# A change to a kernel

A Trainium2 kernel in raw Bass. Each change is traced through the code before it is run; then its result is given, and at the end why.

## The inputs

From the reference program:

~~~python
D_MODEL = 1024
BATCH = 1
SEQ = 1024
DEPTH = 1
DEC_BATCH = 8
DEC_SEQ = 1
PAST_LEN = 8192
PAGE_SIZE = 128
N_META = 16
MIX_WIDTH = D_MODEL
CONV_CH = MIX_WIDTH // 2
CONV_WIDTH = 3
RET_HEADS = 4
QK_DIM = (MIX_WIDTH // 2) // RET_HEADS
V_DIM = (MIX_WIDTH // 2) // RET_HEADS
RET_WIDTH = RET_HEADS * V_DIM
CHUNK = 128
D_FF = 4 * D_MODEL
ROPE_BASE = 10000.0
EPS = 1e-6
IN_WIDTHS = (CONV_CH, CONV_CH, CONV_CH, RET_HEADS * QK_DIM, RET_HEADS * QK_DIM, RET_WIDTH, RET_WIDTH)
IN_TOTAL = sum(IN_WIDTHS)
SPLITS = tuple(int(s) for s in np.cumsum(IN_WIDTHS)[:-1])
kernel_name = "hymba_conv_retention_decode_step"
_drawn_inputs = setup_inputs
def setup_inputs(seed: int = 0) -> dict:
    key = jax.random.key(seed)
    ks = jax.random.split(key, 16)
    f32 = jnp.float32
    return {
        "x_prompt": jax.random.normal(ks[0], (BATCH, SEQ, D_MODEL), f32),
        "x_sample": jax.random.normal(ks[1], (DEC_BATCH, DEC_SEQ, D_MODEL), f32),
        "cache_conv": jax.random.normal(ks[2], (DEPTH, DEC_BATCH, CONV_WIDTH - 1, CONV_CH), f32),
        "state_ret": 0.5 * jax.random.normal(ks[3], (DEPTH, DEC_BATCH, RET_HEADS, QK_DIM, V_DIM), f32),
        "meta_tokens": jax.random.normal(ks[4], (N_META, D_MODEL), f32),
        "norm_mix": 1.0 + 0.02 * jax.random.normal(ks[5], (DEPTH, D_MODEL), f32),
        "w_in": jax.random.normal(ks[6], (DEPTH, D_MODEL, IN_TOTAL), f32) * D_MODEL ** -0.5,
        "conv_w": jax.random.normal(ks[7], (DEPTH, CONV_WIDTH, CONV_CH), f32) * CONV_WIDTH ** -0.5,
        "w_out": jax.random.normal(ks[8], (DEPTH, MIX_WIDTH, D_MODEL), f32) * MIX_WIDTH ** -0.5,
        "norm_mlp": 1.0 + 0.02 * jax.random.normal(ks[9], (DEPTH, D_MODEL), f32),
        "w_up": jax.random.normal(ks[10], (DEPTH, D_MODEL, D_FF), f32) * D_MODEL ** -0.5,
        "w_down": jax.random.normal(ks[11], (DEPTH, D_FF, D_MODEL), f32) * D_FF ** -0.5,
        "norm_final": 1.0 + 0.02 * jax.random.normal(ks[12], (D_MODEL,), f32),
    }
def setup_inputs(seed=0):
    import zlib
    import numpy as np
    out = dict(_drawn_inputs(seed))
    spreads = {}
    factors = {'norm_mlp': 3.573, 'norm_final': 2.859}
    for name, (base, spread) in spreads.items():
        noise = np.random.default_rng([zlib.crc32(name.encode()), seed]).standard_normal(out[name].shape)
        drawn = base * np.exp(spread * noise) if base else spread * noise
        out[name] = __import__('jax').numpy.asarray(drawn.astype(out[name].dtype))
    for name, factor in factors.items():
        out[name] = (out[name] * factor).astype(out[name].dtype)
    return out
~~~

## The kernel

This version passes the check below. Parts that the changes do not touch are left out, as marked.

~~~python
from contextlib import ExitStack
import concourse.bass as bass
import numpy as np
from concourse import mybir
from concourse.alu_op_type import AluOpType as ALU
F32 = mybir.dt.float32
F32R = mybir.dt.float32r
ACT = mybir.ActivationFunctionType
P = 128
D = 1024
META = 16
SEQ = 1024
SAMPLES = 8
# ... lines 14 to 18 left out
KT = D // P
PROMPT = META + SEQ
COLS = PROMPT + SAMPLES
XT = -(-COLS // P)
LAST = COLS - (XT - 1) * P
CHUNKS = XT - 1
SQ = 32
# ... lines 26 to 29 left out
CH = D // 2
# ... lines 31 to 41 left out
HALF = (COLS - META) // 2
TQ = HALF // 2
SEQ_OUT = [(n, l) for n in range(KT) for l in ((0, 1) if n < 4 else (1, 0))]
GROUPS = len(SEQ_OUT)
# ... lines 46 to 48 left out
BANK = (0, 1, 0, 1, 2, 1, 2)
STARTS = (True, True, False, False, True, False, False)
# ... lines 51 to 68 left out
    c0 = META + HALF * half
# ... lines 70 to 82 left out
AHEAD = {}
for _wi in range(5, NW):
    for _i in range(7):
        AHEAD.setdefault(max((3300 + 650 * (_wi - 5) + 55 * _i) // 100, 7 * (_wi - 2) + _i), []).append((_wi, _i))
# ... lines 87 to 93 stand in the diff
EARLY_F, LATE_F = (0, 1, 2, 4, 5, 6), (3, 7)
Y_FREE = {4: 1, 5: 1, 6: 1, 7: 1, 8: 3}
SUM_T, A_T, B_T, C_T, D_T = (7, 10), 8, 11, 12, 13
def dn_cols(ts):
# ... lines 98 to 108 left out
def program(nc, io):
    ctx = ExitStack()
    with ctx:
# ... lines 112 to 119 left out
        def sem(name):
            return ctx.enter_context(nc.semaphore(name))
# ... lines 122 to 140 left out
        OP = 4 * 4 * HALF
# ... lines 142 to 166 left out
        S = at("S", [P], F32, region(512))
# ... lines 168 to 172 left out
        ones = at("ones", [P], F32, region(512))
# ... lines 174 to 188 left out
        o_smp, sq_smp, std_smp, r_smp = (at(n, [SAMPLES], F32, smp + 32 * i) for i, n in enumerate(("o_smp", "sq_smp", "std_smp", "r_smp")))
# ... lines 190 to 207 left out
        up_s = [at(f"up_s{i}", [512], F32, p) for i, p in enumerate((S_NEXT, o2 + 12288, O_END, o2 + 12288 + 2176))]
# ... lines 209 to 223 left out
        FREE = [mid_place(0, j, lo) for j in range(7) for lo in range(2)]
# ... lines 225 to 236 left out
        sq_sum = at("sq_sum", [2, LW], F32, w + OP + 4096)
        sq_last = at("sq_last", [4, LW], F32, FREE[8])
# ... lines 239 to 244 left out
        def late_rows(n, first):
            (r0, l0), (r1, l1) = ACC[n][first], ACC[n][first + 1]
            o0, o1 = (COLS * r + META + HALF * l + EDGE[1] for r, l in ((r0, l0), (r1, l1)))
# ... lines 248 to 251 left out
        def acc(n, which):
            row, half = ACC[n][which]
# ... lines 254 to 262 left out
        pair = [ctx.enter_context(nc.psum_tensor(f"pair{i}", [P, 2, 512], F32)) for i in range(4)]
        bank = [pair[i // 2][:, i % 2, :] for i in range(8)]
        MAIN = bank[0:3]
        O_B, SC_B, KT_B, S_B, SMP_B = bank[3:8]
        XT_B = [(bank[3], bank[4]), (bank[5], bank[6])]
# ... lines 268 to 273 left out
        y_stored = [sem(f"y_stored{i}") for i in range(4)]
# ... lines 275 to 279 left out
        w_gained, w_high, w_ready = sem("w_gained"), sem("w_high"), sem("w_ready")
        main_done, main_read = sem("main_done"), sem("main_read")
        rot_added, q_ready, u_ready, gate_ready = sem("rot_added"), sem("q_ready"), sem("u_ready"), sem("gate_ready")
        conv_done = sem("conv_done")
# ... lines 284 to 290 stand in the diff
        yhi_done, ylo_done = sem("yhi_done"), sem("ylo_done")
        ctail_done, ctailT_done, crows_ready = sem("ctail_done"), sem("ctailT_done"), sem("crows_ready")
        xs_done, h_done, hsq_done, ssq_done = sem("xs_done"), sem("h_done"), sem("hsq_done"), sem("ssq_done")
        sum_done, std2_done, r_moved, rstd2_done = sem("sum_done"), sem("std2_done"), sem("r_moved"), sem("rstd2_done")
# ... lines 295 to 301 left out
        c22_saved, c21_saved = [sem(f"c22_saved{i}") for i in range(2)], [sem(f"c21_saved{i}") for i in range(2)]
        dn_in, dn_sums, dn_high, dn_ready = [sem("dn_in0"), sem("dn_in1")], sem("dn_sums"), sem("dn_high"), sem("dn_ready")
        dn_done, dn_read, a1_copied = sem("dn_done"), sem("dn_read"), sem("a1_copied")
        mid_in, mid_high, mid_ready = [sem(f"mid_in{j}") for j in range(7)], sem("mid_high"), sem("mid_ready")
# ... lines 306 to 312 stand in the diff
        def wait_alone(engine, semaphore, value):
            engine.wait_ge(semaphore, value)
            engine.sem_inc(passed, 1)
        w_in_t = io["w_in"][0].rearrange("(k p) n -> p k n", p=P)
        w_out_t = io["w_out"][0].rearrange("(k p) n -> p k n", p=P)
        w_up_t = io["w_up"][0].rearrange("(k p) n -> p k n", p=P)
        w_down_t = io["w_down"][0].rearrange("(k p) n -> p k n", p=P)
        xp, xs, meta = io["x_prompt"][0], io["x_sample"], io["meta_tokens"]
# ... lines 321 to 330 left out
        SUM_B = bank[1]
# ... lines 332 to 338 left out
        def _(sp):
# ... lines 340 to 345 left out
            def load_x(i):
# ... lines 347 to 351 left out
                if i == 0:
                    sp.dma_start(x_raw[:, s, 0:CH], xp[0:P, 0:CH]).then_inc(x_half, 16)
                    sp.dma_start(ident[:, :], io["ident"]).then_inc(ident_in, 16)
# ... lines 355 to 368 left out
            sp.dma_start(prm_raw[GMLP:GMLP + KT, :], io["norm_mlp"].rearrange("l (k p) -> (l k) p", p=P)).then_inc(prm_in, 16)
            sp.dma_start(prm_raw[CW:CW + 12, :], io["conv_w"].rearrange("l r (c p) -> (l r c) p", p=P)).then_inc(prm_in, 16)
            sp.dma_start(prm_raw[CACHE:PROWS, :], io["cache_conv"].rearrange("l b r (c p) -> (l b r c) p", p=P)).then_inc(prm_in, 16)
# ... lines 372 to 379 left out
            sp.dma_start(cosr[:, :], io["cos_t"]).then_inc(tab_in, 16)
            sp.dma_start(sinr[:, :], io["sin_t"]).then_inc(tab_in, 16)
            sp.dma_start(mask[:, :, :], io["mask_t"]).then_inc(tab_in, 16)
            sp.dma_start(dec[:, :, :], io["dec_t"]).then_inc(tab_in, 16)
            sp.dma_start(hsc[:, :, :], io["hsc_t"]).then_inc(tab_in, 16)
            sp.dma_start(io["new_conv_sample"][0, :, 0, :], io["cache_conv"][0, :, 1, :]).then_inc(conv_out, 16)
# ... lines 386 to 455 left out
            def store_row(q, j):
                which = (0, 6, 2).index(j)
                sp.wait_ge(mid_set, 4 * q + which + 1)
                sp.dma_start(m_dram[q, :, j, :], hid_half(j, 0)).then_inc((first_saved, c22_saved, c21_saved)[which][q % 2], 16)
# ... lines 460 to 485 left out
            def load_h(n, i):
                which = (1, 0, 3, 2)[i]
                f, l = n + 4 * (which // 2), which % 2
# ... lines 489 to 540 left out
            sp.dma_start(gain_f[:, :], io["norm_final"].unsqueeze(0).to_broadcast([P, D])).then_inc(norm_in, 16)
            for i, (l, c0, c1) in enumerate(FINAL):
# ... lines 543 to 545 left out
                r0 = HALF * (l or 0) + c0
                if l is None:
                    for half in range(2):
                        r0 = HALF * half + c0
                        sp.dma_start(io["y_prompt"][0, r0:r0 + n, :], y[n * half:n * half + n, :]).then_inc(y_stored[i % 4], 16)
                elif i == FIRST_LATE:
                    for part in range(2):
                        sp.wait_ge(f_ready, FIRST_LATE + part + 1)
                        sp.dma_start(io["y_prompt"][0, r0:r0 + n, CH * part:CH * part + CH], y[0:n, CH * part:CH * part + CH]).then_inc(y_stored[i % 4], 16)
                elif i == len(FINAL) - 1:
                    sp.wait_ge(f_ready, FIRST_LATE + 5)
                    sp.dma_start(io["y_prompt"][0, r0:r0 + n, 0:CH], y[0:n, 0:CH]).then_inc(y_stored[i % 4], 16)
                else:
# ... lines 559 to 568 stand in the diff
            sp.wait_ge(S_out, 16 * HEADS + 16)
        @block.gpsimd
        def _(pool):
            g = nc.gpsimd
            def gain(slot, loaded, gtile, ktiles=KT, k0=0):
# ... lines 574 to 576 left out
                g.tensor_tensor(wt, wt, gb, ALU.mult).then_inc(w_gained, 1)
# ... lines 578 to 586 left out
            def head(h, last):
                for n in range(INUNITS):
# ... lines 589 to 592 left out
                    if n < 2:
                        for t in range(NT):
# ... lines 595 to 598 left out
                            g.tensor_tensor(dst[:, a0:a1], rot1[:, s, 0:a1 - a0], rot2[:, s, 0:a1 - a0], ALU.add).then_inc(rot_added, 1)
# ... lines 600 to 616 left out
            def residual(n):
                g.tensor_tensor(hid[:, n, META:COLS], x_hi[:, n, META:COLS], x_lo[:, n, META:COLS], ALU.add).then_inc(xs_done, 1)
            def up_sum(u, i):
# ... lines 620 to 632 left out
                if i == 0:
                    g.tensor_tensor(sums[0][:, :], a21, a22, ALU.add).then_inc(up_sums, 1)
# ... lines 635 to 655 left out
            def down_sum(wi):
# ... lines 657 to 664 left out
                g.tensor_tensor(dn_s[0][:, :, :], a21, a22, ALU.add).then_inc(dn_sums, 1)
# ... lines 666 to 679 left out
            def close(q):
                b, n, ts = DN[q]
                c0, c1 = dn_cols(ts)
                for which, seen in ((2, 1), (1, 2), (3, 5)):
                    if which == 3 and q >= NW:
                        add_squares(q - NW)
                    pool.wait_ge(dn_read, 7 * q + (seen if q >= NW else 7))
                    c = acc(n, which)[:, c0:c1]
                    g.tensor_tensor(c, c, a1[:, n, c0:c1], ALU.add).then_inc(closed, 1)
                if q == ND - 1:
                    add_last()
            def add_squares(n):
                for pair_ in ((1,) if n == 0 else (0, 1)):
                    m = 2 * n + pair_
                    pool.wait_ge(hsq_done, GROUPS + m + 1)
                    if m > 1:
                        pool.wait_ge(ssq_done, GROUPS - 2 + m - 1)
                    g.tensor_tensor(sq_sum[:, :, :], sq_sum[:, :, :], sq_part[(m + 1) % 2][:, :, :], ALU.add).then_inc(ssq_done, 1)
            def add_last():
                pool.wait_ge(hsq_done, GROUPS + 7)
                pool.wait_ge(ssq_done, GROUPS - 2 + 5)
                g.tensor_tensor(sq_sum[:, 0, :], sq_sum[:, 0, :], sq_last[:, 0, :], ALU.add).then_inc(ssq_done, 1)
            def gather(n):
                for which in range(4):
                    l = which % 2
                    g.tensor_copy(rest_f[:, n + 4 * (which // 2), 4 * l:4 * l + 4], acc(n, which)[:, 2 * P:EDGE[1]]).then_inc(gathered, 1)
# ... lines 706 to 711 left out
            pool.wait_ge(d_half, 1)
            g.tensor_tensor(y_out[0][:, CH:D], y_out[0][:, CH:D], gain_f[:, CH:D], ALU.mult).then_inc(d_half, 1)
        @block.scalar
        def _(act):
            s = nc.scalar
            def high(slot, dst_slot, used, dst=w_hi):
                if used is not None:
                    act.wait_ge(main_done, used)
                s.activation(dst[:, dst_slot, :], w_raw[:, slot, :], ACT.Copy).then_inc(w_high, 1)
            act.dma_start(prm_raw[GMIX:GMIX + KT, :], io["norm_mix"].rearrange("l (k p) -> (l k) p", p=P)).then_inc(norm_in, 16)
            act.sem_inc(state_out, 16)
            act.sem_inc(S_out, 16)
            def x_high(i, halves=(0, 1)):
# ... lines 725 to 729 left out
                for hf in halves:
                    act.wait_ge(xT_done, 2 * min(i, BLK[0]) + hf + 1)
                    src = XT_B[i % 2][hf][:, :].rearrange("p (k c) -> p k c", c=P)[:, :, 0:rows_of(i)]
                    if i == XT - 1:
                        s.activation(x_end[:, 4 * hf:4 * hf + 4, 0:LAST], src, ACT.Copy)
                        s.activation(x_end[:, 4 * hf:4 * hf + 4, LAST:32], src[:, :, 0:32 - LAST], ACT.Copy)
                        for c0, c1, r0 in ENDS:
                            ins = s.activation(x_hi[:, 4 * hf:4 * hf + 4, c0:c1], src[:, :, r0:r0 + c1 - c0], ACT.Copy)
                    else:
                        ins = s.activation(x_hi[:, 4 * hf:4 * hf + 4, c0:c1], src, ACT.Copy)
                    ins.then_inc(xhi_done, 1)
            for i in range(XT):
# ... lines 742 to 759 left out
                act.wait_ge(x_in[i % 3], 16 * (i // 3 + 1) + 16 * (i == XT - 1))
                s.activation(q_dec[0:rows, 0:D], x_raw[0:rows, i % 3, :], ACT.Square, accum_out=ssq_x[0:rows, i:i + 1]).then_inc(ssqx_done, 1)
                act.wait_ge(ssqx_done, i + 1)
# ... lines 763 to 768 stand in the diff
            act.wait_ge(prm_ready, 3)
# ... lines 770 to 777 stand in the diff
            act.dma_start(io["v_smp"], v[META:LAST, XT - 1, :]).then_inc(vs_out, 16)
            def retention(h, step):
                if step > 0:
                    c = step - 1
# ... lines 782 to 795 left out
            def y_high(parts, l):
                c0, c1 = cols(l)
                for k0, k1 in parts:
                    ins = s.activation(y_hi[:, k0:k1, l, :], y_raw[:, k0:k1, c0:c1], ACT.Copy)
                ins.then_inc(yhi_done, 1)
            def head(h, last):
                for n in range(INUNITS):
                    if n + 1 < INUNITS or not last:
                        act.wait_ge(w_gained, INUNITS * h + n + 2)
                    else:
                        act.wait_ge(raw_in[0], 16 * (LOADS_OUT[0] + 1))
                    high((n + 1) % 3 if n + 1 < INUNITS else 0, (n + 1) % 2, G_HEAD * h + (G_IN + NT * n))
                    for t in range(NT):
# ... lines 809 to 821 left out
                        if j == 11:
                            act.wait_ge(state_new, h + 1)
                            act.dma_start(io["new_ret_sample"][0, :, bass.ds(h, 1), :, :].rearrange("b h d e -> d (b h) e"), state[:, :, :]).then_inc(state_out, 16)
                        if j == 12:
                            s.activation(std_o[:, 0:CHUNKS], ms_o[:, 0:CHUNKS], ACT.Sqrt, scale=1.0 / DK, bias=eps).then_inc(std_ready, 1)
                            act.wait_ge(S_ready, 9 * h + 9)
                            act.dma_start(io["new_ret_prompt"][0, 0, bass.ds(h, 1), :, :].rearrange("h d e -> (h d) e"), S[:, :]).then_inc(S_out, 16)
# ... lines 829 to 840 left out
                if last:
                    for l in range(2):
                        y_high(Y_PARTS[0], l)
                        if l == 0:
                            act.wait_ge(y_ready, 2 * h + 4)
# ... lines 846 to 854 left out
            act.dma_start(io["new_conv_prompt"][0, 0, :, :], c_rows[0:2, :]).then_inc(conv_out, 16)
            act.dma_start(io["new_conv_sample"][0, :, 1, :], c_rows[2:2 + SAMPLES, :]).then_inc(conv_out, 16)
            def square(gi):
# ... lines 858 to 861 left out
                if gi > 2:
                    act.wait_ge(ssq_done, gi - 2)
                s.activation(ssq_h[:, l, :] if n == 0 else h_sq[:, :], hid_half(n, l), ACT.Square).then_inc(hsq_done, 1)
# ... lines 865 to 886 left out
            def std_rows(t):
                act.wait_ge(sum_done, t + 1)
                if t == 1:
                    act.wait_ge(ssq_done, GROUPS - 2)
                for l in range(2):
                    ins = s.activation(std_row[t][0:1, l, :], pair[3][SQ * l:SQ * l + 1, l, 0:TQ], ACT.Sqrt, scale=1.0 / D, bias=eps[SQ * l:SQ * l + 1, :])
                ins.then_inc(std2_done, 1)
# ... lines 894 to 908 left out
            for gi in range(GROUPS):
                n, l = SEQ_OUT[gi]
                if gi % 2 == 0 and n + 1 < KT:
                    act.wait_ge(raw_in[(n + 1) % 2], 16 * (LOADS_OUT[(n + 1) % 2] + (n + 1) // 2 + 1))
                    high((n + 1) % 2, (n + 1) % 2, G_OUT + 3 * n)
# ... lines 914 to 925 left out
            def down_split(wi, i):
                n = dn_slot(wi)
                if wi == 0:
                    act.wait_ge(up_done, 7 * LASTU + i // 2 + 1)
                elif wi < 5:
                    act.wait_ge(dn_done, 7 * (wi - 1) + i + 1)
                elif wi == 5:
                    act.wait_ge(dn_read, 7 * 4)
                elif n < 2:
                    act.wait_ge(dn_done, 7 * (wi - 2) + i + 1)
                else:
                    act.wait_ge(dn_done, 7 * (NW - 4))
                if i in (0, 2, 5):
                    act.wait_ge(dn_in[wi % 2], 64 * (wi // 2 + 1))
                    src = dn_raw[wi % 2][:, 2 * A_OP[i][0] + A_OP[i][1], :, :]
                else:
                    act.wait_ge(dn_sums, 4 * wi + A_OP[i] + 1)
                    src = dn_s[A_OP[i]][:, :, :]
                s.activation(dn_hi[n][i][:, :, :], src, ACT.Copy).then_inc(dn_high, 1)
# ... lines 945 to 949 left out
            def squared(q, which):
                act.wait_ge(up_scaled, 4 * q + which + 1)
                x = (hid_half(0, 0), hid_half(6, 0), hid_half(2, 0), hid_half(3, 1))[which]
# ... lines 953 to 957 left out
            for q in range(UNITS):
                for i in range(7):
# ... lines 960 to 978 left out
                        s.activation(hid_half(0, 0).rearrange("p (t c) -> p t c", c=TQ), pair[0][:, :, 0:TQ], ACT.Copy).then_inc(x_copied, 1)
                    if q and i == 2:
                        squared(q, 0)
                    if q < LASTU:
# ... lines 983 to 991 stand in the diff
                        squared(0, 0)
                        squared(0, 1)
                    if q == 0 and i < 2:
# ... lines 995 to 998 left out
            for q, (b, n, ts) in enumerate(DN):
                for i in range(7):
# ... lines 1001 to 1007 left out
                    if q < 4:
                        down_split(q + 1, i)
                    else:
                        for wi, j in AHEAD.get(7 * q + i, ()):
                            down_split(wi, j)
                    if q == 0 and i == 6:
                        squared(LASTU, 3)
            def piece_squares(n):
                act.wait_ge(closed, 3 if n == 0 else 12 + 3 * n)
                act.wait_ge(dn_read, 7 * (NW - 3 if n == 0 else NW + n))
                for half in range(2):
                    m = 2 * n + half
                    if m > 2:
                        act.wait_ge(ssq_done, GROUPS - 2 + m - 2)
                    to = sq_part[(m + 1) % 2] if m else sq_sum
                    for src, rows in late_rows(n, 2 * half):
                        ins = s.activation(to[:, rows, :], src, ACT.Square)
                    ins.then_inc(hsq_done, 1)
            def last_square(at_):
                which = LAST_ORDER[at_]
                if which:
                    act.wait_ge(closed, 18 + (2, 1, 3).index(which) + 1)
                act.wait_ge(dn_read, 7 * (ND - 1) + LAST_READ[at_])
                s.activation(sq_last[:, which, :], acc(3, which)[:, EDGE[1]:EDGE[2]], ACT.Square).then_inc(hsq_done, 1)
            def late_std(j):
                act.wait_ge(fT_done, SUM_T[j])
                s.activation(std_l[:, 2 * j:2 * j + 2], SUM_B[:, 2 * j:2 * j + 2], ACT.Sqrt, scale=1.0 / D, bias=eps).then_inc(fstd_done, 1)
            piece_squares(0)
            for i in range(REST + 1):
# ... lines 1037 to 1040 left out
                    piece_squares(2)
                act.wait_ge(fT_done, i + 1)
                s.activation(sq_f[0:rows, :, :], final_bank(i)[0:rows, :, :], ACT.Square, accum_out=ssq_f[0:rows, i % 2:i % 2 + 1]).then_inc(fsq_done, 1)
                act.wait_ge(fsq_done, i + 1)
# ... lines 1045 to 1054 stand in the diff
            act.wait_ge(frstd_done, FIRST_LATE + 2)
            act.wait_ge(fT_done, D_T)
            act.wait_ge(y_stored[0], 16 * Y_FREE[END])
            s.activation(y_out[0][:, CH:D], final_bank(END)[:, 1, :], ACT.Copy, scale=rstd_l[:, 3:4]).then_inc(d_half, 1)
            act.wait_ge(d_half, 2)
            act.dma_start(io["y_prompt"][0, HALF * l + c0:HALF * l + c1, CH:D], y_out[0][0:c1 - c0, CH:D]).then_inc(y_stored[0], 16)
        @block.vector
        def _(dve):
# ... lines 1063 to 1066 left out
            dve.sem_inc(y_ready, 2)
            d.memset(eps, EPS).then_inc(const_set, 1)
            d.memset(ones[:, :], 1.0).then_inc(const_set, 1)
            d.memset(rstd_x[:, XT - 1:XT], 0.0).then_inc(const_set, 1)
            def read_v(i):
# ... lines 1072 to 1075 left out
                if i == XT - 1:
                    d.tensor_copy(vt[0:rows, :], MAIN[i % 3][32:32 + rows, :]).then_inc(pack_ready, 1)
                    dve.wait_ge(pack_ready, 3)
                    d.tensor_tensor(vt[0:rows, :], src, vt[0:rows, :], ALU.add).then_inc(pack_ready, 1)
# ... lines 1080 to 1089 left out
            for g in range(4):
# ... lines 1091 to 1095 left out
                else:
                    d.tensor_tensor(fold, fold, rows, ALU.add)
                    d.tensor_tensor(pick, pick, some, ALU.add).then_inc(const_set, 1)
                dve.wait_ge(const_set, 4 + g)
            def x_low(i, halves=(0, 1)):
# ... lines 1101 to 1105 left out
                for hf in halves:
                    dve.wait_ge(xhi_done, 2 * i + hf + 1)
                    src = XT_B[i % 2][hf][:, :].rearrange("p (k c) -> p k c", c=P)[:, :, 0:rows_of(i)]
                    if i == XT - 1:
                        d.tensor_tensor(x_end[:, 4 * hf:4 * hf + 4, 32:32 + LAST], src, x_end[:, 4 * hf:4 * hf + 4, 0:LAST], ALU.subtract).then_inc(pack_ready, 1)
                        for c0, c1, r0 in ENDS:
                            ins = d.tensor_tensor(x_lo[:, 4 * hf:4 * hf + 4, c0:c1], src[:, :, r0:r0 + c1 - c0], x_hi[:, 4 * hf:4 * hf + 4, c0:c1], ALU.subtract)
                    else:
                        ins = d.tensor_tensor(x_lo[:, 4 * hf:4 * hf + 4, c0:c1], src, x_hi[:, 4 * hf:4 * hf + 4, c0:c1], ALU.subtract)
                    ins.then_inc(xlo_done, 1)
# ... lines 1116 to 1143 left out
            def retention(h, step):
# ... lines 1145 to 1148 left out
                elif step > 0:
                    dve.wait_ge(Sinc_done, 9 * h + step + 1)
                    dve.wait_ge(S_ready, 9 * h + step)
                    d.scalar_tensor_tensor(out=S[:, :], in0=S[:, :], scalar=hsc[:, bass.ds(h, 1), GAMP:GAMP + 1].rearrange("p a b -> p (a b)"),
                                           in1=S_B[:, 0:P], op0=ALU.mult, op1=ALU.add).then_inc(S_ready, 1)
# ... lines 1154 to 1464 left out
            def final_norm(i, part=None):
                rows, j = final_rows(i), i % 2
                if part in (None, 0, 2):
                    dve.wait_ge(fstd_done, i + 1)
# ... lines 1469 to 1472 left out
                    if i >= 4:
                        dve.wait_ge(y_stored[i % 4], 16 * Y_FREE[i])
# ... lines 1475 to 1478 left out
                elif part < 2:
                    f0, f1 = CH * part, CH * part + CH
                    ins = d.scalar_tensor_tensor(out=y_out[i % 4][0:rows, f0:f1], in0=final_bank(i)[0:rows, part, :], scalar=rstd_f[0:rows, j:j + 1],
                                                 in1=gain_f[0:rows, f0:f1], op0=ALU.mult, op1=ALU.mult)
                    if part or i == len(FINAL) - 1:
                        ins.then_inc(f_ready, 1)
            def late_norm(i, turned_, part=None):
                dve.wait_ge(fT_done, turned_)
                if part != 1:
                    dve.wait_ge(y_stored[i % 4], 16 * Y_FREE[i])
                h0, h1 = (0, 2) if part is None else (part, part + 1)
                j = i - FIRST_LATE
# ... lines 1491 to 1493 left out
            def late_rstd(j):
                dve.wait_ge(fstd_done, FIRST_LATE + j + 1)
                d.reciprocal(rstd_l[:, 2 * j:2 * j + 2], std_l[:, 2 * j:2 * j + 2]).then_inc(frstd_done, 1)
                dve.wait_ge(frstd_done, FIRST_LATE + j + 1)
            for q, (b, n, ts) in enumerate(DN):
# ... lines 1499 to 1501 left out
                for p, i in enumerate(SPREAD if len(ts) == 1 else IN_TURN):
# ... lines 1503 to 1523 left out
                    elif b == 0 and i in (1, 2, 3, 5):
                        k = (1, 2, 3, 5).index(i)
                        dve.wait_ge(h_back[k], 16 * n + 16)
                        d.tensor_tensor(to, src, split(h_in[:, k, :]), ALU.add).then_inc(dn_read, 1)
                    else:
# ... lines 1529 to 1534 left out
                        d.tensor_tensor(to, src, to, ALU.add).then_inc(dn_read, 1)
# ... lines 1536 to 1540 left out
                        mid_sum(LASTU, i)
                    if b < BLOCKS - 1:
                        for half in range(2):
                            if 7 * n + i - half in MID_LOW[b > 0]:
# ... lines 1545 to 1550 stand in the diff
            late_rstd(1)
            late_norm(FIRST_LATE + 1, B_T)
            late_norm(FIRST_LATE + 2, C_T)
            late_norm(FIRST_LATE + 3, D_T, 0)
        @block.tensor
        def _(pe):
            m_ = nc.tensor
            def three(out, pairs, waits=None, middle=None):
                for i, (sh, sl, mh, ml) in enumerate(pairs):
                    if waits and i in waits:
                        pe.wait_ge(*waits[i])
                    m_.matmul(out, sh, mh, start=i == 0, stop=False)
                    m_.matmul(out, sh, ml, start=False, stop=False)
                    ins = m_.matmul(out, sl, mh, start=False, stop=i == len(pairs) - 1)
                    if middle and i == len(pairs) // 2 - 1:
                        middle()
                return ins
            def transposes(i, ks=range(KT)):
# ... lines 1569 to 1573 left out
                for k in ks:
# ... lines 1575 to 1578 left out
                    ins = m_.transpose(XT_B[i % 2][k // 4][:, P * (k % 4):P * (k % 4) + rows], x_raw[0:rows, i % 3, P * k:P * k + P], ident[0:rows, 0:rows])
                    if k % 4 == 3:
                        ins.then_inc(xT_done, 1)
            def v_rows(i):
# ... lines 1583 to 1587 left out
                if i == XT - 1:
                    pe.wait_ge(pack_ready, 2)
                    for k in range(KT):
                        m_.matmul(MAIN[i % 3][0:56, :], x_end[:, k, :], wv_hi[:, k, :], start=k == 0, stop=False, skip_group_check=True)
                    for k in range(KT):
                        ins = m_.matmul(MAIN[i % 3][0:LAST, :], x_end[:, k, 0:LAST], wv_lo[:, k, :], start=False, stop=k == KT - 1, skip_group_check=True)
                    ins.then_inc(main_done, 1)
                    return
                out = MAIN[i % 3][:, :]
                if i == 0:
                    for k in range(KT):
                        if k == 1:
                            transposes(0, range(4, KT))
                        if k == KT - 2:
                            pe.wait_ge(prm_in, 48)
                            m_.transpose(SMP_B[:, 0:PROWS], prm_raw[0:PROWS, :], ident[0:PROWS, 0:PROWS]).then_inc(prm_t, 1)
# ... lines 1604 to 1606 left out
                        m_.matmul(out, x_hi[:, k, c0:c1], wv_hi[:, k, :], start=k == 0, stop=False)
                        m_.matmul(out, x_lo[:, k, c0:c1], wv_hi[:, k, :], start=False, stop=False)
                        if k:
                            pe.wait_ge(w_ready, k)
                            m_.matmul(out, x_hi[:, k - 1, c0:c1], wv_lo[:, k - 1, :], start=False, stop=False)
                    pe.wait_ge(w_ready, KT)
                else:
                    for k in range(KT):
                        m_.matmul(out, x_hi[:, k, c0:c1], wv_hi[:, k, :], start=k == 0, stop=False)
                        m_.matmul(out, x_lo[:, k, c0:c1], wv_hi[:, k, :], start=False, stop=False)
                        if k < KT - 1:
                            m_.matmul(out, x_hi[:, k, c0:c1], wv_lo[:, k, :], start=False, stop=False)
                m_.matmul(out, x_hi[:, KT - 1, c0:c1], wv_lo[:, KT - 1, :], start=False, stop=True).then_inc(main_done, 1)
            def keep_warm(n):
                for _ in range(n):
                    m_.matmul(MAIN[2][:, 0:P], ones[:, :], ones[:, :], start=True, stop=True)
# ... lines 1623 to 1627 left out
            m_.transpose(SMP_B[:, 0:KT], prm_raw[0:KT, :], ident[0:KT, 0:KT]).then_inc(prm_t, 1)
            keep_warm(WARM[1])
            for i in range(XT):
# ... lines 1631 to 1633 left out
                if i == XT - 2:
                    pe.wait_ge(rstdx_done, XT)
                    m_.transpose(SMP_B[0:XT, 0:P], rstd_x, ident[:, :]).then_inc(prm_t, 1)
# ... lines 1637 to 1639 left out
            def retention(h, step):
                if step == 0:
                    pe.wait_ge(ktok_ready, 2 * h + 1)
                    wait_alone(pe, vtail_ready, h + 1)
                    m_.matmul(S_B[:, 0:P], k_meta[:, :], v_tail[:, :], start=True, stop=True).then_inc(Sinc_done, 1)
# ... lines 1645 to 1663 left out
            def head(h, last):
                for n in range(INUNITS):
                    pe.wait_ge(w_ready, INUNITS * h + (U_IN + n + 1))
                    for t in range(NT):
# ... lines 1668 to 1674 left out
                        if j == 15:
                            def middle():
                                pe.wait_ge(smp_read, 2 * h + 1)
                                m_.matmul(SMP_B[:, SAMPLES:2 * SAMPLES], ones[:, :], sq_smp[:, :], start=True, stop=True).then_inc(smp_done, 1)
# ... lines 1679 to 1681 left out
                        if j == 12:
                            pe.wait_ge(state_new, h + 1)
                            pe.wait_ge(rot_added, 6 * h + 6)
                            for g in range(4):
                                ins = m_.matmul(KT_B[SQ * g:SQ * g + SQ, 0:2 * P], q_rot[:, COLS - SQ:COLS], state[:, 2 * g:2 * g + 2, :].rearrange("p b e -> p (b e)"), start=True, stop=True)
                            ins.then_inc(smp_done, 1)
                        if j == 14:
                            pe.wait_ge(masked, 9 * h + 9)
                            m_.matmul(SMP_B[:, 0:SAMPLES], o_ext[:, :], fold, start=True, stop=True).then_inc(smp_done, 1)
# ... lines 1691 to 1695 left out
            for h in range(HEADS):
                ins = m_.transpose(SMP_B[0:2 + SAMPLES, P * h:P * h + P], c_tail[:, h, :], ident[:, :])
            ins.then_inc(ctailT_done, 1)
            def out_tile(j):
# ... lines 1700 to 1706 left out
                elif j < 6:
                    pe.wait_ge(y_ready, 2 * HEADS + 2)
# ... lines 1709 to 1711 left out
                for idx, k in enumerate(K_ORDER):
# ... lines 1713 to 1716 left out
                    m_.matmul(to, sh, mh, start=idx == 0, stop=False)
                    m_.matmul(to, sh, ml, start=False, stop=False)
                    ins = m_.matmul(to, sl, mh, start=False, stop=idx == KT - 1)
                ins.then_inc(main_done, 1)
            def row_sums(t):
                pe.wait_ge(ssq_done, GROUPS - 2)
# ... lines 1723 to 1725 left out
                for l in range(2):
                    ins = m_.matmul(pair[3][SQ * l:SQ * l + SQ, l, 0:TQ], ones[:, 0:SQ], ssq_h[:, l, TQ * t:TQ * t + TQ], start=True, stop=True)
                ins.then_inc(sum_done, 1)
            for j in range(TILES):
                out_tile(j)
            def product(to, shs, sls, mhs, mls, i):
                last = len(mhs) - 1
                more = not STARTS[i]
                for k in range(len(mhs)):
                    m_.matmul(to, shs[k], mhs[k], start=STARTS[i] and k == 0, stop=False, skip_group_check=more)
                    m_.matmul(to, shs[k], mls[k], start=False, stop=False, skip_group_check=more)
                    ins = m_.matmul(to, sls[k], mhs[k], start=False, stop=k == last, skip_group_check=more)
                return ins
            for q in range(UNITS):
                for i in range(7):
# ... lines 1741 to 1762 left out
                    for t in range(2):
                        ins = product(pair[BANK[i]][:, t, 0:TQ], [up_hi[i][:, k, :] for k in range(4)], [up_lo[i][:, k, :] for k in range(4)],
                                      [b_hi[i][:, k, TQ * t:TQ * t + TQ] for k in range(4)], [b_lo[i][:, k, TQ * t:TQ * t + TQ] for k in range(4)], i)
                    ins.then_inc(up_done, 1)
# ... lines 1767 to 1779 stand in the diff
                if early:
                    pe.wait_ge(closed, 18)
                    pe.wait_ge(dn_read, 7 * (ND - 1))
                else:
                    pe.wait_ge(closed, 12 if i < FIRST_LATE else 21 if FINAL[i][0] else 19)
                if i in (2, 3, 4, 5):
                    pe.wait_ge(f_ready, i - 1)
                if i == FIRST_LATE and not early:
                    pe.wait_ge(dn_read, 7 * ND - 1)
                if i == FIRST_LATE + 1:
                    pe.wait_ge(dn_read, 7 * ND - 0)
                if i == FIRST_LATE + 2:
                    pe.wait_ge(dn_read, 7 * ND)
                    pe.wait_ge(fstd_done, FIRST_LATE + 2)
                if i == FIRST_LATE + 3:
# ... lines 1795 to 1797 left out
                for f in fs:
                    src = rest_f[:, f, :] if l is None else acc(f % 4, 2 * (f // 4) + l)[:, c0:c1]
                    ins = m_.transpose(final_bank(i)[0:final_rows(i), f // 4, P * (f % 4):P * (f % 4) + P], src, ident[:, :])
                ins.then_inc(fT_done, 1)
            for q, (b, n, ts) in enumerate(DN):
                wi = q if q < NW else q - 3
                for p, i in enumerate(SPREAD if len(ts) == 1 else IN_TURN):
# ... lines 1805 to 1830 left out
                    for t in ts:
                        c0, c1 = dn_cols(ts) if len(ts) == 1 else (TQ * t, TQ * t + TQ)
                        ins = product(half_bank(q, i)[:, 0:c1 - c0] if len(ts) == 1 else pair[BANK[i]][:, t, 0:TQ], [dn_hi[wn][i][:, k, :] for k in range(2)], [dn_lo[wn][i][:, k, :] for k in range(2)],
                                      [m_hi[b % 2][i][:, k, c0:c1] for k in range(2)], [m_lo[b % 2][i][:, k, c0:c1] for k in range(2)], i)
                    ins.then_inc(dn_done, 1)
                    if (q, p) in FINAL_AT:
                        final_transposes(FINAL_AT[(q, p)])
                    if (q, p) == EARLY_AT:
                        final_transposes(FIRST_LATE, EARLY_F, True)
            token_sums(0)
            final_transposes(FIRST_LATE, LATE_F)
            final_transposes(FIRST_LATE + 1, range(4))
            token_sums(1)
            final_transposes(FIRST_LATE + 1, range(4, KT))
            final_transposes(FIRST_LATE + 2)
            final_transposes(FIRST_LATE + 3)
def tables():
    f = np.float32
    inv = (f(1) / np.power(f(10000), np.arange(0, DK, 2, dtype=f) / f(DK))).astype(f)
    pos = np.concatenate([np.arange(PROMPT, dtype=f), np.full(SAMPLES, PAST, f)])
# ... lines 1851 to 1857 left out
    for h, g in enumerate(gamma):
# ... lines 1859 to 1874 left out
_OUTS = {
    "y_prompt": (1, SEQ, D),
# ... lines 1877 to 1882 left out
def kernel(**inputs):
# ... lines 1884 to 1886 left out
    arrays, io = {}, {}
# ... lines 1888 to 1891 left out
    for name, a in arrays.items():
        io[name[:-5]] = nc.dram_tensor(name, a.shape, mybir.dt.from_np(a.dtype), kind="ExternalInput").ap()
    for name, shape in _OUTS.items():
        io[name] = nc.dram_tensor(name + "_dram", shape, F32, kind="ExternalOutput").ap()
    io["v_smp"] = nc.dram_tensor("v_smp_dram", (SAMPLES, CH), F32, kind="Internal").ap()
# ... lines 1897 to 1899 left out
~~~

## The check

Each version is built for the chip and then run in the instruction-level simulator with its race detector on. The run must end, and the outputs must be finite and agree with the reference within bounds. A version can fail by a data race, a semaphore race, a deadlock, NaN or inf, wrong values, a read of memory that it has not written, or a refusal by the build. The simulator fills memory that was never written with NaN and refuses most reads of bytes that still belong to an earlier tile.

## Change 1, to the kernel above

~~~diff
--- before.py
+++ after.py
@@ -87,7 +87,7 @@
 EDGE = (0, 2 * P + 4, HALF)
 LATE_L = (1, 0)
 LAST_ORDER, LAST_READ = (0, 3, 1, 2), (4, 5, 6, 7)
-GROUP, GROUP_AT = ((3, 1), (2,)), (9, 10)
+LATE_ADDED = (2, 3)
 LW = EDGE[2] - EDGE[1]
 FINAL = [(l, c, c + P) for l in range(2) for c in (0, P)] + [(None, 2 * P, EDGE[1]), (1, EDGE[1], 388), (1, 388, HALF), (0, EDGE[1], 388), (0, 388, HALF)]
 REST, FIRST_LATE = 4, 5
@@ -284,7 +284,7 @@
         score_done, masked, ktok_ready = sem("score_done"), sem("masked"), sem("ktok_ready")
         turned = sem("turned")
         o_done, o_read, Sinc_done, S_ready = sem("o_done"), sem("o_read"), sem("Sinc_done"), sem("S_ready")
-        std_ready, o_normed, yT_done, y_ready = sem("std_ready"), sem("o_normed"), sem("yT_done"), sem("y_ready")
+        std_ready, o_normed, y_ready = sem("std_ready"), sem("o_normed"), sem("y_ready")
         ksmp_ready, state_dec, state_new = sem("ksmp_ready"), sem("state_dec"), sem("state_new")
         smp_done, smp_read = sem("smp_done"), sem("smp_read")
         silu_done, vtail_ready = sem("silu_done"), sem("vtail_ready")
@@ -306,7 +306,7 @@
         h_back, closed, gathered = [sem(f"h_back{i}") for i in range(4)], sem("closed"), sem("gathered")
         fT_done, fsq_done, fstd_done, frstd_done, f_ready = (sem(n) for n in (
             "fT_done", "fsq_done", "fstd_done", "frstd_done", "f_ready"))
-        d_half = sem("d_half")
+        d_half, late_added = sem("d_half"), sem("late_added")
         dve_own, passed = sem("dve_own"), sem("passed")
         def stores(passes, parity):
             return 16 * ((passes + 1 - parity) // 2)
@@ -559,10 +559,12 @@
                     if i > FIRST_LATE:
                         sp.wait_ge(f_ready, i + 2)
                     more = SAMPLES if l and c1 == HALF else 0
-                    sp.dma_start(io["y_prompt"][0, r0:r0 + n - more, :], y[0:n - more, :]).then_inc(y_stored[i % 4], 16)
+                    full = n - 2 * more
+                    sp.dma_start(io["y_prompt"][0, r0:r0 + full, :], y[0:full, :]).then_inc(y_stored[i % 4], 16)
                     if more:
+                        sp.dma_start(io["y_prompt"][0, r0 + full:r0 + n - more, :], y[full:n - more, :]).then_inc(y_stored[i % 4], 16)
                         sp.dma_start(io["y_sample"].rearrange("b s d -> (b s) d"), y[n - more:n, :]).then_inc(y_stored[i % 4], 16)
-            for i, count in enumerate((5, 3, 3, 2)):
+            for i, count in enumerate((5, 3, 4, 2)):
                 sp.wait_ge(y_stored[i], 16 * count)
             sp.wait_ge(conv_out, 48)
             sp.wait_ge(state_out, 16 * HEADS + 16)
@@ -763,6 +765,8 @@
                 if i == 0:
                     act.wait_ge(const_set, 2)
                 s.activation(std_x[0:rows, i:i + 1], ssq_x[0:rows, i:i + 1], ACT.Sqrt, scale=1.0 / D, bias=eps[0:rows, :]).then_inc(stdx_done, 1)
+            act.wait_ge(w_gained, 1)
+            high(0, 0, None)
             act.wait_ge(rstdx_done, XT)
             act.wait_ge(prm_t, 3)
             s.activation(r_rows[0:XT, :], SMP_B[0:XT, 0:P], ACT.Copy).then_inc(prm_ready, 1)
@@ -770,8 +774,6 @@
             act.dma_start(rx_dram[META:PROMPT].rearrange("(c p) -> c p", p=P), r_rows[0:CHUNKS, :]).then_inc(rx_moved, 16)
             for c0, c1, r0 in ENDS:
                 act.dma_start(rx_dram[c0:c1].unsqueeze(0), r_rows[CHUNKS:XT, r0:r0 + c1 - c0]).then_inc(rx_moved, 16)
-            act.wait_ge(w_gained, 1)
-            high(0, 0, None)
             act.wait_ge(rx_moved, 48)
             act.dma_start(rstd_b[:, :], rx_dram[0:COLS].unsqueeze(0).to_broadcast([P, COLS])).then_inc(rx_moved, 16)
             act.wait_ge(main_read, G_IN)
@@ -983,9 +985,13 @@
                         for u, j in SPLITS.get((q, i), ((q + 1, i),)):
                             up_split(u, j)
                     else:
+                        if i == 5:
+                            down_split(0, 5)
+                            down_split(0, 6)
                         for j in ((), (0,), (1,), (2,), (3,), (4, 5), ())[i]:
                             mid_split(j)
-                        down_split(0, i)
+                        if i < 5:
+                            down_split(0, i)
                     if q and i in (4, 5):
                         squared(q, i - 3)
                     if q == 0 and i == 6:
@@ -1045,10 +1051,9 @@
                 if i >= 2:
                     act.wait_ge(frstd_done, i - 1)
                 s.activation(std_f[0:rows, i % 2:i % 2 + 1], ssq_f[0:rows, i % 2:i % 2 + 1], ACT.Sqrt, scale=1.0 / D, bias=eps[0:rows, :]).then_inc(fstd_done, 1)
-            for i in range(3):
+            for i in range(4):
                 last_square(i)
             late_std(0)
-            last_square(3)
             late_std(1)
             END = len(FINAL) - 1
             l, c0, c1 = FINAL[END]
@@ -1545,6 +1550,14 @@
                                 mid_low(7 * (b + 1) + MID_LOW[b > 0][7 * n + i - half], half)
                     if (q, p) in NORM_AT:
                         final_norm(*NORM_AT[(q, p)])
+            for i in range(1, 4):
+                which = LAST_ORDER[i]
+                total = sq_sum[:, which % 2, :]
+                dve.wait_ge(hsq_done, GROUPS + 7 + i)
+                dve.wait_ge(ssq_done, GROUPS - 2 + 6)
+                if i > 1:
+                    dve.wait_ge(late_added, i - 1)
+                d.tensor_tensor(total, total, sq_last[:, which, :], ALU.add).then_inc(late_added, 1)
             late_rstd(0)
             late_norm(FIRST_LATE, A_T, 0)
             late_norm(FIRST_LATE, A_T, 1)
@@ -1767,13 +1780,10 @@
                     if q == 0 and i < 2:
                         row_sums(i)
             def token_sums(j):
-                pe.wait_ge(ssq_done, GROUPS - 2 + (6 if LATE_L[j] == 0 else 5))
-                pe.wait_ge(hsq_done, GROUPS + GROUP_AT[j])
+                pe.wait_ge(late_added, LATE_ADDED[j])
                 for tile in range(2):
                     c0, c1 = (c - EDGE[1] for c in FINAL[FIRST_LATE + 2 * j + tile][1:])
-                    src = [sq_sum[:, LATE_L[j], c0:c1]] + [sq_last[:, which, c0:c1] for which in GROUP[j]]
-                    for k, sq in enumerate(src):
-                        ins = m_.matmul(SUM_B[:, 2 * j + tile:2 * j + tile + 1], sq, ones[:, 0:1], start=k == 0, stop=k == len(src) - 1)
+                    ins = m_.matmul(SUM_B[:, 2 * j + tile:2 * j + tile + 1], sq_sum[:, LATE_L[j], c0:c1], ones[:, 0:1], start=True, stop=True)
                 ins.then_inc(fT_done, 1)
             def final_transposes(i, fs=range(KT), early=False):
                 l, c0, c1 = FINAL[i]
~~~

### Trace

1. The hunks in order.
- `GROUP, GROUP_AT` give way to `LATE_ADDED = (2, 3)`.
- Semaphore `yT_done` is dropped and `late_added` is declared.
- SP splits the `more` store of `y_prompt` in two; the final count for `y_stored[2]` goes from 3 to 4.
- ACT moves `wait_ge(w_gained, 1); high(0, 0, None)` ahead of the `r_rows` copy and the `rx_dram` DMAs.
- In the last up unit, ACT moves `down_split(0, 5)` and `(0, 6)` to the head of step i = 5.
- ACT issues all four `last_square` before `late_std(0)`.
- DVE gains three adds of `sq_last` into `sq_sum`, counted on `late_added`.
- PE `token_sums` waits on `late_added` and runs one matmul per tile into `SUM_B` (bank 1).

2. Shapes. COLS = 1048, HALF = 516, EDGE = (0, 260, 516), LW = 256, GROUPS = 16. FINAL[5..8] = (1,260,388), (1,388,516), (0,260,388), (0,388,516). `more` = 8 only at i = 6, slot 2. With n = 128 rows (its definition is left out), `full` = 112. The stores cover y rows 0:112 and 112:120, with 120:128 going to `y_sample`. DRAM rows are 904:1016 and 1016:1024, disjoint and ending at SEQ. All three DMAs follow `sp.wait_ge(f_ready, 8)`. For `more` = 0, `full` = n as before.

3. `y_stored[2]`: i = 2 gives one DMA and i = 6 three, total 4, matching the new count. Can `Y_FREE[6]` = 1 be met by a different DMA? DVE waits for 16 before `late_norm(6)`, and the i = 6 stores need the `f_ready` that norm raises, so only the i = 2 store can meet it. The final wait of 64 needs all four. The slot 0 count stays 5: i = 0, two at i = 4, the SP half and the ACT half at i = 8.

4. `yT_done`: no printed line uses the name, and no hunk removes a use. The rest of the file is left out.

5. The moved `high(0, 0, None)` reads `w_raw[:, 0]` after `w_gained` ≥ 1 and writes `w_hi[:, 0]`. It now precedes the waits on `rstdx_done` = XT, `prm_t` = 3 and `prm_ready` = 3. Does `w_hi` slot 0 alias a buffer still live then, or does the first `gain` depend on ACT's `r_rows` copy? The placement of `w_hi` and the waits in `gain` are left out. The printed `prm_t` increments are the gain transpose, the parameter transpose and the `rstd_x` transpose; the gains come from the first. No `w_high` increment lies between the old and new positions, so its count keeps its order.

6. `down_split` order in unit LASTU. Before: j = 0..6 at steps 0..6. After: 0..4 at steps 0..4, then 5 and 6 at the start of step 5. The `dn_high` increments keep the order 0..6. For wi = 0 the guard is `up_done` ≥ 7·LASTU + i // 2 + 1: +3 for j = 5, +4 for j = 6. That write guard on `dn_hi` travels inside the function. PE reaches +4 after product 3 of that unit, whose operands ACT split in the previous unit, so ACT is not waiting on its own later work. j = 5 waits on `dn_in[0]` ≥ 64, already met at j = 0.

7. j = 6 waits on `dn_sums` ≥ A_OP[6] + 1 from Pool's `down_sum(0)`. Could Pool stand before that sum behind a wait for `mid_split(4)`, `(5)` or `squared(LASTU, 2)`, now issued later? j = 1, 3 and 4 already wait on three of the four sums of wi = 0 by step 4, so `down_sum(0)` is under way. Its inner waits and Pool's order are left out.

8. `hsq_done` counts. `piece_squares` (0), (1), (2) give two each: GROUPS + 1..6, matching Pool's `GROUPS + m + 1` for m ≤ 5. `last_square` at_ = 0..3 writes `sq_last` rows 0, 3, 1, 2 and raises the count to GROUPS + 7, 8, 9, 10. The old GROUP_AT (9, 10) agrees: rows (3, 1) complete at +9, row 2 at +10. All increments come from ACT, whose queue the Trainium skill's page "PSUM — Partial Sum Buffer" calls strict FIFO.

9. The DVE loop by hand. i = 1: which = 3, total row 1, waits `hsq_done` ≥ 24, which covers row 3. i = 2: which = 1, row 1, waits ≥ 25 and `late_added` ≥ 1. i = 3: which = 2, row 0, waits ≥ 26 and `late_added` ≥ 2. The same-engine read-after-write on row 1 between i = 1 and i = 2, which the Trainium skill's page "VectorE: DVE Perf Modes" says needs a semaphore, is closed by the `late_added` wait. Both inputs are full-partition fp32 SBUF, starting in the same quadrant.

10. Race with Pool on `sq_sum`? Pool adds m = 1..5 (counts GROUPS − 2 + 1..5 = 15..19), then `add_last` on row 0 (20). DVE waits on `ssq_done` ≥ 20 before any add, so every Pool write has completed. ACT's write of `sq_sum` at m = 0 precedes Pool's m = 1 through `hsq_done`. No later writer exists.

11. Values. Row 1 = pieces + rows 3 and 1, as old GROUP[0] with LATE_L[0] = 1. Row 0 = pieces + row 0 (Pool) + row 2, as old GROUP[1]. `token_sums(0)` reads row 1 after `late_added` ≥ 2, when both adds are done; the third add touches row 0 only. `token_sums(1)` reads row 0 after ≥ 3. The dropped PE waits on `ssq_done` and `hsq_done` are implied through DVE's waits.

12. Deadlock? `last_square(3)` needs `closed` ≥ 18 + 0 + 1 = 19 and `dn_read` ≥ 7·ND. DVE posts all `dn_read` in the DN loop before its new adds, and Pool's closes need only `dn_read` and earlier squares. `add_last` needs `hsq_done` ≥ 23 after Pool's last close; at_ = 0 needs only `dn_read`. The chain then runs ACT squares, DVE adds, PE `token_sums(0)`, ACT `late_std(0)`, DVE `late_rstd(0)`. ACT squares no longer wait on PE here, and no edge points back.

13. PSUM bank 1 is also a DN product bank. `token_sums(0)` now sits behind `hsq_done` ≥ 25, hence `dn_read` ≥ 7·(ND − 1) + 6, the same guard as the old GROUP_AT 9; in practice stronger is not needed. Does `token_sums(1)` write bank 1 while `late_std(0)` reads columns 0:2? Before, `hsq_done` ≥ GROUPS + 10 came from `last_square(3)`, issued on ACT after `late_std(0)`, so the PE write followed that read. Now `last_square(3)` comes before `late_std(0)`, and `late_added` ≥ 3 says nothing about it.

14. Remaining PE waits between the two sums. `final_transposes(5, LATE_F)` waits on `closed` ≥ 21, `f_ready` ≥ 4 and `dn_read`. `final_transposes(6, range(4))` waits on `closed` ≥ 21 and `dn_read` ≥ 7·ND; i = 6 is not in (2, 3, 4, 5). The `fstd_done` wait applies to i = 7 only, after `token_sums(1)`. `f_ready` ≥ 4 comes from the early final norms, which DVE issues in the DN loop, before `late_rstd(0)`. So nothing printed orders PE's matmuls into `SUM_B[:, 2:4]` after ACT's read of `SUM_B[:, 0:2]`. ACT starts on `fT_done` ≥ 7 while PE goes on through six transposes to the write. The PSUM page states that two engines on one bank and quadrant collide even at disjoint columns; both accesses span all 128 partitions.

15. Weighing. Counts, values and the SBUF orderings close on printed lines. Steps 5 and 7 rest partly on omitted lines. The one fault shown by printed lines is the lost ordering in steps 13 and 14: the ACT read in `late_std(0)` and the PE write in `token_sums(1)` share bank 1 with no semaphore path on any schedule. The bytes are disjoint, so the outputs could be right if the detector went by address alone. The forecast is a PSUM bank conflict reported as a data race.

Verdict before the run: it fails with a data race (chance of passing: 36 in 100).

### Result

The version failed with a data race.

~~~text
PsumBankConflict: PSUM bank conflict (core 0): Activation READ(pair0) and the earlier PE WRITE(pair0) both use PSUM bank 1, partitions 0-31, and nothing orders them: the earlier instruction is PE instruction #8145 and engine Activation is only synchronized with PE instructions through #8137.
Prior Instruction I-15682 :  PE Matmult out=[dt.float32@pair0_set+515:[[1024, 128], [1, 1]]] in=[dt.float32@ones_89_set:[[128, 128], [1, 1]], dt.float32@sq_sum_258_set+128:[[512, 128], [1, 128]]] start_tensor_calc=True stop_tensor_calc=True tile_size=(128, 128) tile_position=(0, 0)  update:S[fT_done]++1
Current Instruction I-4611 : ACT Activation wait:S[fT_done]>=7 out=[dt.float32@small_91_set+68:[[104, 128], [1, 2]]] in=[dt.float32@pair0_set+512:[[1024, 128], [1, 2]], dt.float32@small_91_set:[[104, 128], [1, 1]], 0.0009765625, 0] func=ActivationFunctionType.Sqrt  update:S[fstd_done]++1
~~~

## Why change 1 failed

Another version passed the same check. Against the failing version:

~~~diff
--- before.py
+++ after.py
@@ -1781,6 +1781,8 @@
                         row_sums(i)
             def token_sums(j):
                 pe.wait_ge(late_added, LATE_ADDED[j])
+                if j:
+                    pe.wait_ge(fstd_done, FIRST_LATE + 1)
                 for tile in range(2):
                     c0, c1 = (c - EDGE[1] for c in FINAL[FIRST_LATE + 2 * j + tile][1:])
                     ins = m_.matmul(SUM_B[:, 2 * j + tile:2 * j + tile + 1], sq_sum[:, LATE_L[j], c0:c1], ones[:, 0:1], start=True, stop=True)
~~~

`SUM_B` is `bank[1]`, the second half of `pair0`. I-4611 reads offsets 512 and 513 after `fT_done` ≥ 7, which is `late_std(0)`. I-15682 writes offset 515, column 3, from `sq_sum` row 0, columns 128:256, which is tile 1 of `token_sums(1)`. ACT is synchronized through PE #8137. Two `LATE_F` transposes, four for `range(4)` and two matmuls make 8 more, reaching #8145.

Both accesses stand in the kernel before the change. There `token_sums(1)` waited for `hsq_done` ≥ GROUPS + 10, raised by `last_square(3)`, which ACT issued after `late_std(0)`. The change moves `last_square(3)` ahead of `late_std(0)`, so `pe.wait_ge(late_added, LATE_ADDED[j])` no longer implies that the read has finished.

The deciding rule comes from the Trainium skill, page "PSUM — Partial Sum Buffer", and the message agrees with it: two engines may not use one bank and quadrant unordered, even at disjoint columns.

The passing version adds `pe.wait_ge(fstd_done, FIRST_LATE + 1)` for j = 1. The `range(REST + 1)` loop gives five increments, and `late_std(0)` gives the sixth on the reading instruction itself, so the wait cures the fault. By that page, an overlap on a chip raises `PSUM_COLLISION` and can corrupt the values read; whether the two accesses overlap in time there is not run.

The trace in hindsight. The forecast was right. Steps 13 and 14 decided it: they found the ordering lost with the move of `last_square(3)` and showed that no printed wait replaces it before `token_sums(1)`. The message settles the doubt in step 15: for two engines in PSUM the detector goes by bank and quadrant, not by address. The passing version keeps the moved `high` and `down_split` calls, so the doubts of steps 5 and 7 do not arise in the simulator. Steps 2, 4, 5, 6, 7, 8, 9 and 14 rested partly on left-out lines, and "in practice stronger is not needed" in step 13 was asserted without a test.

To carry over. When a change reorders instructions on one engine or replaces a semaphore wait, list what the old wait implied through that engine's queue order. Then check every PSUM bank that another engine reads or writes afterwards, by bank and quadrant rather than by column.
